# A change to a kernel

A Trainium2 kernel in raw Bass. Each change is traced through the code before it is run; then its result is given, and at the end why.

## The inputs

From the reference program:

~~~python
D_MODEL = 1024
BATCH = 1
SEQ = 256
DEPTH = 2
N_HEADS = 16
HEAD_DIM = D_MODEL // N_HEADS
N_KV_GROUPS = 4
HEADS_PER_GROUP = N_HEADS // N_KV_GROUPS
N_BRANCH = 3
CMP_LEN = 32
CMP_STRIDE = 16
CMP_HIDDEN = 4 * HEAD_DIM
SLC_LEN = 64
SLC_TOP_N = 16
WINDOW = 512
Q_BLOCK = 64
D_FF = 2816
CONV_WIDTH = 3
RMS_EPS = 1e-6
NEG_INF = -1e30
FORCE_SCORE = 1e30
CHUNK = 64
D_RWKV = D_MODEL // 2
RWKV_HEAD = 64
RWKV_HEADS = D_RWKV // RWKV_HEAD
LORA_W = 64
LORA_A = 64
LORA_V = 32
LORA_G = 160
RWKV_GN_EPS = 64e-5
D_MLSTM = D_MODEL // 2
MLSTM_HEADS = 4
MLSTM_HEAD = D_MLSTM // MLSTM_HEADS
CONV_W = 4
MLSTM_NORM_EPS = 1e-5
D_FF_2 = ((8 * D_MODEL // 3 + 255) // 256) * 256
NORM_EPS = 1e-6
HALF = 0.5
RW_SPLITS = (D_RWKV, D_RWKV, D_RWKV, LORA_W, LORA_A, LORA_G)
ML_SPLITS = (D_MLSTM, D_MLSTM, D_MLSTM, D_MLSTM, MLSTM_HEADS, MLSTM_HEADS)
N_RW_IN = 3 * D_RWKV + LORA_W + LORA_A + LORA_G
N_ML_IN = 4 * D_MLSTM + 2 * MLSTM_HEADS
N_GATE = 2 * D_MODEL
def setup_inputs(seed=0):
    out = dict(first_inputs(seed))
    for name, value in second_inputs(seed + 1).items():
        if name != "x":
            out[name + "_2"] = value
    return out
def setup_inputs(seed=0):
    import zlib
    import numpy as np
    out = dict(_drawn_inputs(seed))
    spreads = {}
    factors = {'kv_ada_b': 7.822,
     'rw_w_up_2': 3.368,
     'rw_a0_2': 4.443,
     'rw_k_k_2': 2.786,
     'rw_gn_w_2': 4.45,
     'rw_gn_b_2': 8.0,
     'vres_bias_2': 64.0,
     'ml_conv_b_2': 8.0,
     'ml_i_bias_2': 64.0,
     'ml_norm_w_2': 4.163,
     'ffn2_norm_2': 2.909,
     'vres_down_2': 8.0,
     'vres_up_2': 8.0}
    for name, (base, spread) in spreads.items():
        noise = np.random.default_rng([zlib.crc32(name.encode()), seed]).standard_normal(out[name].shape)
        drawn = base * np.exp(spread * noise) if base else spread * noise
        out[name] = jnp.asarray(drawn.astype(out[name].dtype))
    for name, factor in factors.items():
        out[name] = (out[name] * factor).astype(out[name].dtype)
    return out
~~~

## The kernel

This version passes the check below. Parts that the changes do not touch are left out, as marked.

~~~python
from contextlib import ExitStack
import numpy as np
import concourse.bass as bass
from concourse import mybir
P = 128
TOK = 256
D = 1024
KC = D // P
TILE_COLS = 256
TILE = KC * TILE_COLS
RING = 3
SLOTS = 3
HALF = TILE // 2
# ... lines 14 to 17 left out
NH, NG, DH = 16, 4, 64
N_CMP, CMP_LEN, CMP_STRIDE = 15, 32, 16
MOD_COLS = 72 + 72 + 16
ADA_TILES = MOD_COLS * P // TILE_COLS
# ... lines 22 to 55 left out
    "half": dict(update=4), "ffn": dict(tile=FFN_TILES, half=2 * FFN_TILES, front=HALVES, ffn=1, sums=1),
    "conv": dict(tile=12, half=24, front=12), "lin4": dict(tile=4, half=8, pre=1, sums=1),
    "kv": dict(tile=10, half=20, front=10), "nsa": dict(tile=5, half=10, front=5),
# ... lines 59 to 63 left out
    def __init__(self, kind, at, mod=None, gain=None, source=None, rhs=None, layer=None, riders=()):
        self.kind, self.mod, self.gain, self.source, self.rhs, self.layer = kind, mod, gain, source, rhs, layer
        self.riders = list(riders)
        self.tile, self.half, self.front = at["tile"], at["half"], at["front"]
        self.norm, self.pre, self.turn, self.sums = at["norm"], at["pre"], at["turn"], at["sums"]
        self.post, self.update, self.ffn, self.branch = at["post"], at["update"], at["ffn"], at["branch"]
        self.scaled = at["scaled"]
# ... lines 71 to 74 left out
RIDER_AT = []
# ... lines 76 to 78 left out
def make_plan():
# ... lines 80 to 86 left out
        st, weights = plan[-1], USES[kind].get("tile", 0)
        st.tiles, n = [], at["tile"]
# ... lines 89 to 98 left out
        st.ada = len(RIDER_AT)
# ... lines 100 to 116 left out
    for layer in range(2):
        add("norm", mod=None, gain=f"ffn1{layer}")
        add("ffn")
        add("half")
        add("norm", mod=None, gain=f"mix{layer}")
# ... lines 122 to 124 left out
        add("lin4", rhs="u")
        add("resid")
        add("norm", mod=None, gain=f"ffn2{layer}")
        add("ffn")
        add("half")
    add("final", mod=None, gain="final")
    return plan, at
PLAN, TOTAL = make_plan()
# ... lines 133 to 138 stand in the diff
    return 2.0 ** (-8.0 * (head + 1) / NH)
def split_halves():
    out, run = [], 0
    for st in PLAN:
        n = USES[st.kind].get("half", 0)
        out += [(st.tiles[i // 2], i % 2, run) for i in range(n)]
    return out
SPLIT = split_halves()
class Steps:
    def __init__(self, sem, names):
        self.sem, self.names, self.made = sem, names, 0
        self.value = {n: i + 1 for i, n in enumerate(names)}
    def step(self, name):
        assert self.names[self.made] == name, (name, self.names[self.made])
        self.made += 1
        return self.sem, 1
    def at(self, name):
        return self.sem, self.value[name]
# ... lines 157 to 215 left out
def rwkv_steps(l):
# ... lines 217 to 230 left out
    for lv in range(1, LEVELS):
        first, last = extra_pe.get(lv, ([], []))
        pe += [f"U{lv}_{T}" for T in halves] + first + [f"D{lv}_{T}" for T in halves]
        pe += [f"Tr{lv}_{T}" for T in halves] * (lv < LEVELS - 1) + last
        first, last = extra_act.get(lv, ([], []))
# ... lines 236 to 252 left out
def build(nc, consts_d, vecs_d, c_d, x_d, last_d, cmp_d, lora_d, weights_d, row_d, out_d):
    with ExitStack() as ctx:
        def sb(name, cols, dtype=F32):
            return ctx.enter_context(nc.sbuf_tensor(name, [P, cols], dtype))
        def sem(name):
            return ctx.enter_context(nc.semaphore(name))
        consts, vecs = sb("const_sb", NCONST), sb("vec_sb", NVEC)
        ring = [sb(f"ring{i}", TILE) for i in range(RING)]
# ... lines 261 to 267 stand in the diff
        work = sb("work", 23296)
        bank = [ctx.enter_context(nc.psum_tensor(f"bank{i}", [P, 512], F32)) for i in range(8)]
        FRONT, SPARE = (4, 5), 6
        cond = v_first
        def K(name):
            a, n = CONST[name]
            return consts[:, a:a + n]
        def V(name, i=0, n=1):
            a = VEC[name][0] + i
            return vecs[:, a:a + n]
        def tiles(t, n=KC, w=TOK):
            return t[:, :].rearrange("p (j t) -> p j t", j=n) if w is None else \
                t[:, 0:n * w].rearrange("p (j t) -> p j t", j=n)
        hi3, lo3, y3, sq3 = tiles(h_hi), tiles(h_lo), tiles(y), tiles(sq)
        rings = [r[:, :].rearrange("p (h k c) -> p h k c", h=2, k=KC) for r in ring]
        whi3, wlo3 = ([r[:, :].rearrange("p (k c) -> p k c", k=KC) for r in w] for w in (w_hi, w_lo))
        def carve(start, *dims):
            n = int(np.prod(dims))
            assert start + n <= 23296, (start, n)
            v = work[:, start:start + n]
            if len(dims) == 2:
                v = v.rearrange("p (a b) -> p a b", a=dims[0])
            if len(dims) == 3:
                v = v.rearrange("p (a b c) -> p a b c", a=dims[0], b=dims[1])
            if len(dims) == 4:
                v = v.rearrange("p (a b c d) -> p a b c d", a=dims[0], b=dims[1], c=dims[2])
            return v
        def half(b, i):
            return bank[b][:, i * TOK:(i + 1) * TOK]
        def pair(b):
            return bank[b][:, :].rearrange("p (a t) -> p a t", a=2)
        def quad(b):
# ... lines 300 to 307 stand in the diff
        c_landed = sem("c_landed")
        tile_landed = [sem(f"tile_landed{i}") for i in range(RING)]
        halves_left = sem("halves_left")
# ... lines 311 to 318 stand in the diff
        post_cols, row_saved, row_landed = sem("post_cols"), sem("row_saved"), sem("row_landed")
        cond_ready, mods_taken = sem("cond_ready"), sem("mods_taken")
        gains_ready, u_ready = sem("gains_ready"), sem("u_ready")
        row_scaled, lora_landed = sem("row_scaled"), sem("lora_landed")
        out_ready, out_stored = sem("out_ready"), sem("out_stored")
        cmp_landed = sem("cmp_landed")
        def steps(name):
            return Steps(sem(name), STEPS.get(name, []))
        conv_vec, conv_pool = steps("conv_vector"), steps("conv_pool")
        kv_pe, kv_vec, kv_act, kv_pool = (steps(f"kv_{e}") for e in ("tensor", "vector", "scalar", "pool"))
# ... lines 329 to 334 stand in the diff
        kz = carve(0, 2, NG, 2, TOK)
        vz = carve(4096, 16, 2, P)
        blocks = carve(8192, 2, 16, NG * N_CMP)
        hid = carve(10112, 2, 2, NG * N_CMP)
        w1 = carve(11496, 2, 16, 256)
        w2, hid_tok = carve(20264, 384), carve(20776, 512)
        kcz = carve(10352, NG, 2, N_CMP)
        vcz = carve(10472, NG, 2, P)
# ... lines 343 to 376 left out
        S = act_t[:, 0:256].rearrange("p (j v) -> p j v", j=4)
        small, mu_rest = sb("small", 64), sb("mu_rest", 16)
        ss, ms, rs, root_of = small[:, 48:52], small[:, 52:54], small[:, 54:56], small[:, 56:57]
# ... lines 380 to 385 left out
        def _(sp):
            sp.dma_start(cond[:, :], c_d).then_inc(c_landed, 16)
            for n in range(RING):
                sp.dma_start(ring[n][:, :], weights_d[n]).then_inc(tile_landed[n], 16)
# ... lines 390 to 392 left out
            with sp.Fori(1, N_TILES // RING) as turn:
                for n in range(RING):
                    sp.wait_ge(halves_left, turn * (2 * RING) + 2 * (n + 1 - RING))
                    sp.dma_start(ring[n][:, :], weights_d[bass.ds(turn * RING + n, 1)].rearrange("a p c -> p (a c)")
                                 ).then_inc(tile_landed[n], 16)
            for m in range(N_TILES // RING * RING, N_TILES):
                sp.wait_ge(halves_left, 2 * (m + 1 - RING))
                sp.dma_start(ring[m % RING][:, :], weights_d[m]).then_inc(tile_landed[m % RING], 16)
# ... lines 401 to 406 left out
        def _(pe):
            def tile_wait(n, turn=0):
                pe.wait_ge(tile_landed[n % RING], (turn + (n // RING + 1)) * 16)
            def front_wait(f, extra=0):
                if isinstance(extra, int) and f + extra < 2:
                    return
                pe.wait_ge(front_taken, extra + (f - 1))
            def mm(out, lhsT, rhs, start, stop, skip=False):
                return nc.tensor.matmul(out, lhsT, rhs, start=start, stop=stop, skip_group_check=skip)
            def mm3(out, w_hi_, w_lo_, a_hi, a_lo, start, stop, skip=False):
                mm(out, w_hi_, a_hi, start, False, skip)
                mm(out, w_hi_, a_lo, False, False, skip)
                return mm(out, w_lo_, a_hi, False, stop, skip)
            def half_wait(q, extra=0):
                n, c, _ = SPLIT[q]
                pe.wait_ge(halves_left, extra + (2 * n + c + 1))
            def keep_clock(b, n):
                for _ in range(n):
                    mm(bank[b][:, 0:P], K("ones"), K("ident"), True, True)
            def turn(st):
                if st.turn == 0:
                    pe.wait_ge(consts_landed, 16)
                if st.mod == (1, 1):
# ... lines 430 to 447 stand in the diff
                    ins = mm3(bank[b][:, :], a_hi[:, t], a_lo[:, t], w_hi[w][:, c], w_lo[w][:, c], start, stop)
# ... lines 449 to 466 stand in the diff
                    w = (q + i) % SLOTS
                    for k in range(KC):
                        ins = mm3(half(FRONT[f % 2], i), whi3[w][:, k, :], wlo3[w][:, k, :], hi3[:, k, :], lo3[:, k, :],
                                  k == 0, k == KC - 1)
                    ins.then_inc(half_used, 1)
            def down(st, q, hh, turn=0):
                half_wait(q, turn * 6)
                pe.wait_ge(hidden_ready, turn * 2 + (HALVES * st.ffn + hh + 1))
                a = slice(hh % 2 * TOK, (hh % 2 + 1) * TOK)
                spread(q % SLOTS, act_hi[:, a], act_lo[:, a], hh == 0, hh == HALVES - 1).then_inc(half_used, 1)
            def ffn(st):
                q = st.half
                gate_up(st, q, 0, first=True)
# ... lines 480 to 488 left out
                    pattern(0)
                    with pe.Fori(0, FFN_STEPS - 2) as turn:
                        pattern(1, turn)
                gate_up(st, q + 6 * FFN_STEPS - 4, HALVES - 1)
                down(st, q + 6 * FFN_STEPS - 2, HALVES - 2)
                down(st, q + 6 * FFN_STEPS - 1, HALVES - 1)
            def linear(st, n_tiles, wait=None, first=0):
# ... lines 496 to 508 stand in the diff
            def token_major(st, n_tiles, cols, first):
                for t in range(first, first + n_tiles):
                    f = st.front + t
                    front_wait(f)
                    for i in range(-(-cols // P)):
                        q = st.half + 2 * t + i
                        half_wait(q)
                        w, n = q % SLOTS, min(cols, P)
                        for c in range(2):
                            ts = slice(c * P, (c + 1) * P)
                            for k in range(KC):
                                if cols < P and c == 1 and k == KC - 1:
                                    half_wait(q + 1)
                                ins = mm3(half(FRONT[f % 2], c)[:, i * P:i * P + n], hi3[:, k, ts], lo3[:, k, ts],
                                          whi3[w][:, k, 0:n], wlo3[w][:, k, 0:n], k == 0, k == KC - 1)
                        ins.then_inc(half_used, 1 if cols > P else 2)
            def out_linear(st):
                for k in range(KC):
                    q = st.half + k
                    half_wait(q)
                    pe.wait_ge(h_ready, 8 * st.pre + k + 1)
                    spread(q % SLOTS, hi3[:, k, :], lo3[:, k, :], k == 0, k == KC - 1).then_inc(half_used, 1)
            def wait_h(st):
                return lambda k: pe.wait_ge(h_ready, 8 * st.pre - 8 + k + 1)
            def kv(st):
# ... lines 534 to 558 left out
            def nsa(st):
# ... lines 560 to 579 left out
                def turn(u):
# ... lines 581 to 588 left out
                    ins.then_inc(*at_pe.step(f"turned{u}"))
# ... lines 590 to 614 left out
                        ins = nc.tensor.transpose(quad(2 + i % 2)[0:N_CMP, m, :], pc[:, qt, 4 * q4 + m, :], K("ident"))
# ... lines 616 to 622 left out
            def lin_half(st, t, c, wait=None, last=False, ks=range(KC)):
                f, q = st.front + t, st.half + 2 * t + c
                if c == 0 and 0 in ks:
                    front_wait(f)
                half_wait(q)
                w = q % SLOTS
                for k in ks:
                    if wait:
                        wait(k)
                    if last and k == KC - 1:
                        half_wait(q + 1)
                    ins = mm3(half(FRONT[f % 2], c), whi3[w][:, k, :], wlo3[w][:, k, :], hi3[:, k, :], lo3[:, k, :],
                              k == 0, k == KC - 1)
                if KC - 1 in ks:
                    ins.then_inc(half_used, 2 if last else 1)
            def tok_half(st, t, i):
                f, q = st.front + t, st.half + 2 * t + i
                if i == 0:
                    front_wait(f)
                half_wait(q)
# ... lines 643 to 648 left out
                ins.then_inc(half_used, 1)
            def branch_half(st, t, i):
                f, q = st.front + t + i, st.half + 2 * t + i
                front_wait(f)
                half_wait(q)
# ... lines 654 to 658 left out
                ins.then_inc(half_used, 1)
            def mix(st):
# ... lines 661 to 664 left out
                        ins = nc.tensor.transpose(bank[7][:, c * P:(c + 1) * P], rows[:, 0, c * P:(c + 1) * P], K("ident"))
# ... lines 666 to 687 left out
                def m_sums(p):
                    b = 2 if p == 0 else 0
                    pe.wait_ge(*(M.act.at("em_copy") if p == 0 else M.vec.at("gap7")))
                    if p == 0:
                        pe.wait_ge(front_taken, st.front + 7)
# ... lines 693 to 711 left out
                def low(slot, rhs, name):
                    for j in range(4):
                        ins = mm(half(6 + j // 2, j % 2), lora[:, slot, j * P:(j + 1) * P], rhs, True, True)
                    return ins.then_inc(*R.pe.step(name))
# ... lines 716 to 723 left out
                def r_g():
                    pe.wait_ge(*R.act.at("a"))
                    pe.wait_ge(*R.vec.at("lora_tail"))
                    for j in range(4):
                        mm(half(6 + j // 2, j % 2), lora[:, 2, j * P:(j + 1) * P], lora_in[:, 1, :], True, False)
                        ins = mm(half(6 + j // 2, j % 2), lora[:, 3, j * P:(j + 1) * P], lora_in[:, 2, :], False, True)
                    ins.then_inc(*R.pe.step("g"))
                def r_vg():
                    pe.wait_ge(*R.act.at("g_taken1"))
                    low(3, lora_in[:, 3, :], "vg")
                def r_kk():
                    pe.wait_ge(*R.act.at("kk_sq"))
                    pe.wait_ge(*M.vec.at("centred1"))
                    for j in range(4):
                        ins = mm(half(j // 2, j % 2), K("blk"), e2[:, j, :], True, True)
                    ins.then_inc(*R.pe.step("kk_norm"))
                def r_rk():
                    pe.wait_ge(*M.act.at("var_ln1"))
                    pe.wait_ge(*R.vec.at("rk3"))
# ... lines 743 to 750 stand in the diff
                lin_half(st, 2, 1)
                m_rows()
                lin_half(st, 3, 0)
                m_em()
                lin_half(st, 3, 1)
                lin_half(st, 4, 0)
                lin_half(st, 4, 1)
                tok_half(st, 5, 0)
# ... lines 759 to 762 left out
                lin_half(st, 7, 0)
# ... lines 764 to 813 left out
                def turned_tokens(i, T, b):
# ... lines 815 to 818 left out
                    ins.then_inc(*R.pe.step(f"turned{i}_{T}"))
# ... lines 820 to 845 left out
                pe.wait_ge(front_taken, st.front + 24)
# ... lines 847 to 964 left out
        def _(act):
            def fn(out, in_, f, bias=0.0, scale=1.0, **kw):
                return nc.scalar.activation(out, in_, f, bias=bias, scale=scale, **kw)
            at_half = [0, 0]
            def hi(q, turn=0):
                n, c, _ = SPLIT[q]
                act.wait_ge(tile_landed[n % RING], turn * 16 + (n // RING + 1) * 16)
                if not (isinstance(turn, int) and q < SLOTS):
                    act.wait_ge(half_used, turn * 6 + (q + 1 - SLOTS))
                fn(w_hi[q % SLOTS][:, :], ring[n % RING][:, c * HALF:(c + 1) * HALF], ACT.Copy).then_inc(hi_ready, 1)
            def advance(to):
                while at_half[0] <= to and at_half[0] < N_HALVES and SPLIT[at_half[0]][2] == at_half[1]:
                    hi(at_half[0])
                    at_half[0] += 1
            def open_run():
# ... lines 980 to 985 stand in the diff
                if p >= 2:
                    act.wait_ge(squares_ready, 4 * st.norm + p - 1)
                fn(piece(sq, 2 + p % 2), src, ACT.Square, accum_out=ss[:, p:p + 1]).then_inc(squares_ready, 1)
            def root(st, t):
                act.wait_ge(inv_ready, 2 * st.norm + t + 1)
                fn(rs[:, t:t + 1], ms[:, t:t + 1], ACT.Sqrt, scale=float(D)).then_inc(root_ready, 1)
            def x_wait(st):
                def wait(p):
                    if st.x_from is None:
                        act.wait_ge(x_landed, 16)
                    else:
                        act.wait_ge(x_ready, st.update - 4 + p + 1)
                return wait
            def norm(st):
                open_run()
                if st.norm:
                    advance(st.half + 1)
                ready = x_wait(st)
                for p in range(4):
                    ready(p)
# ... lines 1006 to 1028 stand in the diff
                            continue
                    ins.then_inc(h_hi_ready, 1)
            def final(st):
                ready = x_wait(st)
                for p in range(4):
                    ready(p)
                    square(st, p, piece(x, p))
# ... lines 1036 to 1041 stand in the diff
                    if p == 2:
                        root(st, 0)
                root(st, 1)
            def parts(st, src, wait):
                for j in range(KC):
                    wait(j)
                    fn(hi3[:, j, :], src(j), ACT.Copy).then_inc(h_hi_ready, 1)
            def ffn(st):
                q = st.half
                def gate(hh, j, turn=0):
                    f = st.front + hh
                    act.wait_ge(half_used, turn * 6 + (q + j + 1))
                    if not (isinstance(turn, int) and f < 2):
                        act.wait_ge(front_taken, turn * 2 + (f - 1))
# ... lines 1056 to 1078 left out
            def nsa(st):
                advance(st.half + 3)
                act.wait_ge(*kv_pe.at("hidden"))
                fn(hid_tok[0:NG * N_CMP, :], bank[7][0:NG * N_CMP, :], ACT.Gelu_apprx_tanh).then_inc(*kv_act.step("gelu"))
                advance(st.half + 9)
                act.wait_ge(half_used, st.half + 10)
                act.wait_ge(front_taken, st.front + 4)
                fn(gate_tok[:, :, :], pair(FRONT[(st.front + 4) % 2])[:, :, 0:3 * NH], ACT.Sigmoid
                   ).then_inc(front_taken, 1)
# ... lines 1088 to 1090 left out
                def exps(u):
                    nk = (u // 2 % 2 + 1) * P
                    act.wait_ge(*at_vec.at(f"max{u}"))
                    for br in range(2):
                        nc.scalar.activation(s_buf[u % 3][:, br, 0:nk], s_buf[u % 3][:, br, 0:nk], ACT.Exp,
                                             bias=at_small[:, 2 * (u % 2) + br:2 * (u % 2) + br + 1], scale=1.0,
                                             accum_out=at_small[:, 8 + 2 * (u % 2) + br:8 + 2 * (u % 2) + br + 1]
                                             ).then_inc(*at_act.step(f"exp{u}_{br}"))
                def copy(u):
                    qt = u // 2 % 2
                    act.wait_ge(*at_pe.at(f"turned{u}"))
# ... lines 1102 to 1105 left out
                    fn(o, a, ACT.Copy).then_inc(*at_act.step(f"pt{u}"))
# ... lines 1107 to 1111 left out
            def mix(st):
# ... lines 1113 to 1116 left out
                def scaled(t, out, scale, bias=None):
                    f = st.front + t
                    act.wait_ge(half_used, st.half + 2 * t + 2)
                    for c, o in enumerate(out):
                        ins = fn(o, half(FRONT[f % 2], c), ACT.Identity, scale=scale[c], bias=bias[c] if bias else 0.0)
                    ins.then_inc(row_scaled, 1)
# ... lines 1123 to 1128 left out
                def silu(p):
                    act.wait_ge(front_taken, st.front + p + 2)
                    fn(qk[:, 2 * p:2 * p + 2, :], qk[:, 2 * p:2 * p + 2, :], ACT.Silu).then_inc(*M.act.step(f"silu{p}"))
                def take(t, out, f, step=None):
                    n = st.front + t
                    act.wait_ge(half_used, st.half + 2 * t + 2)
                    act.wait_ge(front_taken, n)
                    ins = fn(out, pair(FRONT[n % 2]), f)
                    ins.then_inc(front_taken, 1)
# ... lines 1138 to 1150 left out
                fn(rt[:, 2, :], rt[:, 2, :], ACT.Ln, bias=1.0).then_inc(*M.act.step("ln_f"))
# ... lines 1152 to 1156 left out
                fn(rows[64:68, 2, :], rt[:, 4, :], ACT.Exp, scale=-1.0).then_inc(*M.act.step("em_row"))
# ... lines 1158 to 1181 left out
                act.wait_ge(front_taken, st.front + 8)
                fn(small[:, 0:1], m_o[:, 1, 0:1], ACT.Copy).then_inc(*M.act.step("sig_o0"))
                go(20)
                take(8, m_o[:, 2:4, :], ACT.Sigmoid)
                act.wait_ge(front_taken, st.front + 9)
                fn(small[:, 0:1], m_o[:, 3, 0:1], ACT.Copy).then_inc(*M.act.step("sig_o1"))
# ... lines 1188 to 1191 left out
                act.wait_ge(front_taken, st.front + 10)
# ... lines 1193 to 1256 left out
                fn(e8[:, :, :], e5[:, :, :], ACT.Exp, scale=-EXP_MINUS_HALF).then_inc(*R.act.step("E"))
# ... lines 1258 to 1260 left out
                fn(y_hi[:, :, :], y_b[:, :, :], ACT.Copy).then_inc(*M.act.step("yb_hi"))
# ... lines 1262 to 1268 left out
                def tokens(i, T, b):
                    act.wait_ge(*R.pe.at(f"turned{i}_{T}"))
                    fn(flat(tok[i], T), bank[b][:, :], ACT.Copy).then_inc(*R.act.step(f"tok{i}_{T}"))
                def flat(t, T):
                    return t[:, 2 * T:2 * T + 2].rearrange("p c j t -> p (c j t)")
                def a_v(T):
                    act.wait_ge(*R.pe.at(f"AV_{T}"))
                    fn(flat(av, T), bank[4 + T][:, :], ACT.Copy).then_inc(*R.act.step(f"AV_{T}"))
                for i in range(4):
                    tokens(i, 0, 4 + i)
                for T in range(2):
                    act.wait_ge(*R.pe.at(f"X0t_{T}"))
                    fn(flat(X, T), bank[1 + 2 * T][:, :], ACT.Copy).then_inc(*R.act.step(f"X0_{T}"))
                for lv in range(1, LEVELS - 1):
# ... lines 1283 to 1287 left out
                    for T in range(2):
                        act.wait_ge(*R.pe.at(f"Tr{lv}_{T}"))
                        fn(flat(X_t, T), bank[1 + 2 * T][:, :], ACT.Copy).then_inc(*R.act.step(f"Xt{lv}_{T}"))
# ... lines 1291 to 1295 left out
                for T in range(2):
                    act.wait_ge(*R.pe.at(f"W_{T}"))
                    fn(flat(wneg, T), bank[4 + T][:, :], ACT.Copy, scale=-1.0).then_inc(*R.act.step(f"W_{T}"))
                    act.wait_ge(*R.pe.at(f"XK_{T}"))
                    fn(flat(xkt, T), bank[2 * T][:, :], ACT.Copy).then_inc(*R.act.step(f"XK_{T}"))
            def gates(st, R):
                def take(t):
                    f = st.front + t
                    act.wait_ge(half_used, st.half + 2 * t + 2)
                    fn(sgate[:, 2 * t:2 * t + 2, :], pair(FRONT[f % 2]), ACT.Sigmoid).then_inc(front_taken, 1)
# ... lines 1306 to 1324 left out
                fn(y_hi[:, :, :], y_a[:, :, :], ACT.Copy).then_inc(*R.act.step("ya_hi"))
# ... lines 1326 to 1332 left out
            for st in PLAN:
# ... lines 1334 to 1343 left out
                elif st.kind == "lin4":
                    if st.rhs == "conv_y":
                        act.wait_ge(half_used, st.half)
# ... lines 1347 to 1349 left out
                    else:
                        act.wait_ge(half_used, st.half - 4)
                        for j in range(KC):
                            act.wait_ge(u_ready, 4 * st.branch - 4 + j // 2 + 1)
                            fn(hi3[:, j, :], u[:, j, :], ACT.Copy).then_inc(h_hi_ready, 1)
# ... lines 1355 to 1369 left out
        def _(pool):
# ... lines 1371 to 1381 left out
            for st in PLAN:
# ... lines 1383 to 1392 left out
                elif st.kind == "lin4" and st.rhs == "conv_y":
                    pool.wait_ge(half_used, st.half)
# ... lines 1395 to 1399 left out
                elif st.kind == "mix":
# ... lines 1401 to 1404 left out
                    pool.wait_ge(h_ready, 8 * st.pre)
                    nc.gpsimd.memset(S[:, :, :], 0.0).then_inc(*R.pool.step("S0"))
        @block.vector
        def _(dve):
            tt, ts_, stt = nc.vector.tensor_tensor, nc.vector.tensor_scalar, nc.vector.scalar_tensor_tensor
            cp = nc.vector.tensor_copy
            at_half = [0, SPLIT[0][2]]
            GROUPS = [0, 0, 0]
            def lo(q, turn=0):
                n, c, _ = SPLIT[q]
# ... lines 1415 to 1420 stand in the diff
                    n, c, _ = SPLIT[at_half[0]]
                    while c and n + 1 in RIDER_OF:
                        n += 1
                        modulate(n)
                    at_half[0] += 1
            def modulate(n):
                a = RIDER_OF[n]
                w = ring[n % RING][:, :].rearrange("p (g k) -> p g k", g=2)
                dve.wait_ge(tile_landed[n % RING], (n // RING + 1) * 16)
                if a:
                    dve.wait_ge(halves_left, 2 * (RIDER_AT[a - 1] + 1))
                for g in range(2):
                    col = ADA_COL[a] + g
# ... lines 1434 to 1436 left out
                ins.then_inc(halves_left, 2)
                if a % 4 == 3:
                    finish_group(ADA_COL[a - 3], n)
            def finish_group(c0, n):
                dve.wait_ge(halves_left, 2 * (n + 1))
# ... lines 1442 to 1444 left out
                tt(m, m, V("mod_b", c0, 8), ALU.add).then_inc(mods_taken, 1)
                GROUPS[0] += 1
                dve.wait_ge(mods_taken, GROUPS[0])
                q, what = (6, (c0 - 144) // 8) if c0 >= 144 else (c0 // 24, c0 // 8 % 3)
                if what == 1:
                    g = V("kv_norm", 0, 8) if q == 6 else V("norm_g", 16 * q, 8)
                    stt(out=pre_gain[:, 8 * q:8 * q + 8], in0=m, scalar=1.0, in1=g, op0=ALU.add, op1=ALU.mult
                        ).then_inc(gains_ready, 1)
                    GROUPS[1] += 1
                    dve.wait_ge(gains_ready, GROUPS[1])
                if what == 2:
                    stt(out=post_gain[:, 8 * q:8 * q + 8], in0=m, scalar=1.0 if q % 3 == 1 else 0.5,
                        in1=V("norm_g", 16 * q + 8, 8), op0=ALU.mult, op1=ALU.mult).then_inc(post_cols, 1)
            def ada(st):
                dve.wait_ge(cond_ready, 1)
                for n in RIDER_AT[:st.ada]:
                    modulate(n)
# ... lines 1462 to 1467 stand in the diff
            def inverse(st, t):
                dve.wait_ge(squares_ready, 4 * st.norm + 2 * t + 2)
                ts_(ms[:, t:t + 1], ss[:, 2 * t:2 * t + 1], ss[:, 2 * t + 1:2 * t + 2], D * RMS_EPS, ALU.add, ALU.add
# ... lines 1471 to 1504 stand in the diff
                    bank_wait(st, p)
                    tt(piece(y, p), bank[p][:, :], piece(row, p % 2), ALU.mult).then_inc(z_ready, 1)
                    if p == 2:
                        inverse(st, 0)
                for p in range(4):
                    dve.wait_ge(z_ready, 4 * st.post + p + 1)
                    dve.wait_ge(root_ready, 2 * st.norm + p // 2 + 1)
                    stt(out=piece(x, p), in0=piece(y, p), scalar=rs[:, p // 2:p // 2 + 1], in1=piece(x, p),
                        op0=ALU.mult, op1=ALU.add).then_inc(x_ready, 1)
                    if p == 0:
                        inverse(st, 1)
            def final(st):
                for t in range(2):
                    inverse(st, t)
                dve.wait_ge(row_landed, 16 * 7)
                for p in range(4):
                    dve.wait_ge(root_ready, 2 * st.norm + p // 2 + 1)
                    stt(out=piece(y, p), in0=piece(x, p), scalar=rs[:, p // 2:p // 2 + 1], in1=piece(row, p % 2),
                        op0=ALU.mult, op1=ALU.mult).then_inc(out_ready, 1)
            def parts(st, src, first=0, last=KC):
                for j in range(first, last):
                    dve.wait_ge(h_hi_ready, 8 * st.pre + j + 1)
                    tt(lo3[:, j, :], src(j), hi3[:, j, :].bitcast(F32), ALU.subtract).then_inc(h_ready, 1)
            def take(st, t, out, n=2):
                f = st.front + t
                advance(st.half + 2 * t + 3)
                dve.wait_ge(half_used, st.half + 2 * t + 2)
                cp(out, pair(FRONT[f % 2])[:, 0:n, :]).then_inc(front_taken, 1)
            def ffn(st):
                q = st.half
                def gated(hh, turn=0, slot_free=None):
# ... lines 1536 to 1538 left out
                    tt(act_t[:, a], silu_t[:, (f % 2) * TOK:(f % 2 + 1) * TOK], half(FRONT[f % 2], 1), ALU.mult
                       ).then_inc(front_taken, 1)
                    if slot_free is not None:
                        dve.wait_ge(half_used, turn * 6 + slot_free)
                    dve.wait_ge(front_taken, turn * 2 + (f + 1))
                    cp(act_hi[:, a], act_t[:, a]).then_inc(hidden_hi, 1)
                    dve.wait_ge(hidden_hi, turn * 2 + (h + 1))
                    tt(act_lo[:, a], act_t[:, a], act_hi[:, a].bitcast(F32), ALU.subtract).then_inc(hidden_ready, 1)
# ... lines 1547 to 1568 left out
            def bank_wait(st, p):
                if p < 3:
                    dve.wait_ge(y_sums, 3 * st.sums - 3 + p + 1)
                else:
                    dve.wait_ge(half_used, st.half)
# ... lines 1574 to 1578 left out
            def resid(st):
                for p in range(4):
                    bank_wait(st, p)
                    tt(piece(x, p), bank[p][:, :], piece(x, p), ALU.add).then_inc(x_ready, 1)
# ... lines 1583 to 1600 left out
            def conv(st):
                dve.wait_ge(*conv_pool.at("pad"))
                for t in range(12):
                    p, g = t // 3, t % 3
                    take(st, t, conv_z[:, 8 * g + 2 * p:8 * g + 2 * p + 2, :])
                    if g == 2 and p < 3:
                        dve.wait_ge(front_taken, st.front + t + 1)
                        conv_rows(p)
            def kv(st):
                for t in range(4):
                    f, s = st.front + t, t // 2
                    advance(st.half + 2 * t + 3)
                    dve.wait_ge(half_used, st.half + 2 * t + 2)
# ... lines 1614 to 1624 left out
                    ins.then_inc(front_taken, 1)
                dve.wait_ge(front_taken, st.front + 4)
                cp(small[:, 0:1], V("pos")).then_inc(*kv_vec.step("blocks"))
                dve.wait_ge(*kv_pool.at("zero"))
                for t in range(4):
                    f, br = st.front + 4 + t, t // 2
                    advance(st.half + 2 * (4 + t) + 3)
                    dve.wait_ge(half_used, st.half + 2 * (4 + t) + 2)
# ... lines 1633 to 1636 left out
                    ins.then_inc(front_taken, 1)
                for br in range(2):
                    f = st.front + 8 + br
                    advance(st.half + 2 * (8 + br) + 3)
                    dve.wait_ge(half_used, st.half + 2 * (8 + br) + 2)
# ... lines 1642 to 1646 left out
                    ins.then_inc(front_taken, 1)
            def again(st):
                advance(st.half + 1)
                dve.wait_ge(half_used, st.half)
# ... lines 1651 to 1662 left out
            def nsa(st):
# ... lines 1664 to 1709 left out
                def first(u):
# ... lines 1711 to 2115 left out
def constant_array():
# ... lines 2117 to 2127 left out
    for lv in range(LEVELS):
        b = 1 << lv
        first, second = (s, u) if lv == 0 else (u, s)
# ... lines 2131 to 2169 left out
def weight_tiles(a):
# ... lines 2171 to 2208 left out
    kv = a["kv_w"].reshape(D, 3, 2, NG * DH)
# ... lines 2210 to 2271 left out
~~~

## The check

Each version is built for the chip and then run in the instruction-level simulator with its race detector on. The run must end, and the outputs must be finite and agree with the reference within bounds. A version can fail by a data race, a semaphore race, a deadlock, NaN or inf, wrong values, a read of memory that it has not written, or a refusal by the build. The simulator fills memory that was never written with NaN and refuses most reads of bytes that still belong to an earlier tile.

## Change 1, to the kernel above

~~~diff
--- before.py
+++ after.py
@@ -133,6 +133,7 @@
 N_TILES = TOTAL["tile"]
 N_HALVES = TOTAL["half"]
 ADA_COL = [2 * i for i in range(36)] + [144 + 2 * i for i in range(8)] + [72 + 2 * i for i in range(36)]
+GROUPS_MADE = [ADA_COL[4 * i] for i in range(ADA_TILES // 4)]
 RIDER_OF = {n: a for a, n in enumerate(RIDER_AT)}
 assert len(RIDER_AT) == ADA_TILES
 def slope(head):
@@ -261,7 +262,7 @@
         w_hi, w_lo = ([sb(f"w_{e}{i}", HALF, F32R) for i in range(SLOTS)] for e in ("hi", "lo"))
         h_hi, h_lo = sb("h_hi", KC * TOK, F32R), sb("h_lo", KC * TOK, F32R)
         x, y, sq = sb("x", KC * TOK), sb("y", KC * TOK), sb("sq", KC * TOK)
-        act_t, silu_t, diag = sb("act_t", 2 * TOK), sb("silu_t", 2 * TOK), sb("diag", 2 * P)
+        act_t, silu_t = sb("act_t", 2 * TOK), sb("silu_t", 2 * TOK)
         act_hi, act_lo = sb("act_hi", 2 * TOK, F32R), sb("act_lo", 2 * TOK, F32R)
         mods, pre_gain, post_gain = sb("mods", MOD_COLS), sb("pre_gain", 56), sb("post_gain", 48)
         v_first = sb("v_first", 4 * TOK)
@@ -300,8 +301,12 @@
             return bank[b][:, :].rearrange("p (a t) -> p a t", a=4)
         def piece(t, p):
             return t[:, p * 512:(p + 1) * 512]
-        def chunk(j):
-            return bank[j % 4][:, j // 4 * TOK:(j // 4 + 1) * TOK]
+        def chunk(st, j):
+            if j < 4:
+                return half(j, 0)
+            return half(6 if j < 6 else FRONT[(st.front + 1) % 2] if st.mod == (1, 1) else 7, j % 2)
+        def chunk_turned(st, j):
+            return 8 * st.turn + (j + 1 if j < 4 else 6 if j < 6 else 8)
         def mod_col(layer, sub, what):
             return 72 * layer + 24 * sub + 8 * what
         consts_landed, vecs_landed, x_landed = sem("consts_landed"), sem("vecs_landed"), sem("x_landed")
@@ -311,8 +316,10 @@
         hi_ready, half_used = sem("hi_ready"), sem("half_used")
         front_taken, silu_ready = sem("front_taken"), sem("silu_ready")
         hidden_hi, hidden_ready = sem("hidden_hi"), sem("hidden_ready")
+        h_full = sem("h_full")
+        x_scaled = [sem(f"x_scaled{t}") for t in range(2)]
         squares_ready, meansq_ready, inv_ready = sem("squares_ready"), sem("meansq_ready"), sem("inv_ready")
-        root_ready, diag_ready, turned = sem("root_ready"), sem("diag_ready"), sem("turned")
+        root_ready, turned = sem("root_ready"), sem("turned")
         z_ready = sem("z_ready")
         h_scaled, h_hi_ready, h_ready = sem("h_scaled"), sem("h_hi_ready"), sem("h_ready")
         y_sums, x_ready = sem("y_sums"), sem("x_ready")
@@ -329,6 +336,7 @@
         at_pe, at_vec, at_act, at_pool = (steps(f"attention_{e}") for e in ("tensor", "vector", "scalar", "pool"))
         ML = [Engines(steps, f"mlstm{l}") for l in range(2)]
         RW = [Engines(steps, f"rwkv{l}") for l in range(2)]
+        xs = carve(23296 - 2048, 4, 512)
         conv_z = carve(0, 24, TOK)
         conv_v = carve(6144, 8, ZW)
         conv_y = carve(6144 + 8 * ZW, 8, TOK)
@@ -430,18 +438,15 @@
                     compress()
                 else:
                     keep_clock(SPARE, KEEP_BEFORE.get(st.x_from, 0))
-                for j, t in ([(j, 0) for j in range(4)] + [(j, 1) for j in range(4)]
-                             + [(j, t) for j in range(4, KC) for t in range(2)]):
-                    if j == 0:
-                        pe.wait_ge(diag_ready, 2 * st.turn + t + 1)
-                    if j >= 4 and t == 0 and st.mod is None:
-                        pe.wait_ge(h_ready, 8 * st.pre + j - 3)
-                    elif j >= 4 and t == 0:
-                        pe.wait_ge(h_scaled, 8 * st.scaled + j - 3)
-                    ins = mm(chunk(j)[:, t * P:(t + 1) * P], x[:, t * D + j * P:t * D + (j + 1) * P],
-                             diag[:, t * P:(t + 1) * P], True, True)
-                    if t == 1:
-                        ins.then_inc(turned, 1)
+                pe.wait_ge(front_taken, st.front) if st.front else None
+                for o in range(2):
+                    for t in range(2):
+                        pe.wait_ge(x_scaled[t], 2 * st.turn + o + 1)
+                        for j in range(4 * o, 4 * o + 4):
+                            ins = nc.tensor.transpose(chunk(st, j)[:, t * P:(t + 1) * P],
+                                                      xs[:, 2 * t + o, j % 4 * P:(j % 4 + 1) * P], K("ident"))
+                            if t == 1:
+                                ins.then_inc(turned, 1)
             def spread(w, a_hi, a_lo, start, stop):
                 for b in range(4):
                     t, c = slice(b // 2 * P, (b // 2 + 1) * P), slice(b % 2 * 512, (b % 2 + 1) * 512)
@@ -449,18 +454,20 @@
                     if stop and b < 3:
                         ins.then_inc(y_sums, 1)
                 return ins
+            def first_tile(q, f, wait):
+                half_wait(q + 1)
+                for k in range(KC):
+                    wait(k)
+                    for i in range(2):
+                        w = (q + i) % SLOTS
+                        ins = mm3(half(FRONT[f % 2], i), whi3[w][:, k, :], wlo3[w][:, k, :], hi3[:, k, :],
+                                  lo3[:, k, :], k == 0 and i == 0, k == KC - 1, True)
+                ins.then_inc(half_used, 2)
             def gate_up(st, q, hh, turn=0, first=False):
                 f = st.front + hh
                 front_wait(f, turn * 2)
                 if first:
-                    half_wait(q + 1)
-                    for k in range(KC):
-                        pe.wait_ge(h_ready, 8 * st.pre - 8 + k + 1)
-                        for i in range(2):
-                            w = (q + i) % SLOTS
-                            ins = mm3(half(FRONT[f % 2], i), whi3[w][:, k, :], wlo3[w][:, k, :], hi3[:, k, :],
-                                      lo3[:, k, :], k == 0 and i == 0, k == KC - 1, True)
-                    ins.then_inc(half_used, 2)
+                    first_tile(q, f, wait_h(st))
                     return
                 for i in range(2):
                     half_wait(q + i, turn * 6)
@@ -496,13 +503,14 @@
                 for t in range(first, first + n_tiles):
                     f = st.front + t
                     front_wait(f)
+                    if t == first and wait:
+                        first_tile(st.half + 2 * t, f, wait)
+                        continue
                     for c in range(2):
                         q = st.half + 2 * t + c
                         half_wait(q)
                         w = q % SLOTS
                         for k in range(KC):
-                            if t == first and c == 0 and wait:
-                                wait(k)
                             ins = mm3(half(FRONT[f % 2], c), whi3[w][:, k, :], wlo3[w][:, k, :], hi3[:, k, :],
                                       lo3[:, k, :], k == 0, k == KC - 1)
                         ins.then_inc(half_used, 1)
@@ -743,8 +751,8 @@
                     for j in range(4):
                         ins = mm(half(2 + j // 2, j % 2), K("blk"), e8[:, j, :], True, True)
                     ins.then_inc(*R.pe.step("rk_sum"))
-                lin_half(st, 0, 0, wait_h(st))
-                lin_half(st, 0, 1)
+                front_wait(st.front)
+                first_tile(st.half, st.front, wait_h(st))
                 lin_half(st, 1, 0)
                 lin_half(st, 1, 1)
                 lin_half(st, 2, 0)
@@ -980,6 +988,9 @@
                 if at_half[0] < N_HALVES and SPLIT[at_half[0]][2] != at_half[1]:
                     act.wait_ge(halves_left, 2 * SPLIT[at_half[0]][0])
                     at_half[1] = SPLIT[at_half[0]][2]
+            def gain_count(c):
+                return sum((g - 144) // 8 == 1 if g >= 144 else g // 8 % 3 == 1
+                           for g in GROUPS_MADE[:GROUPS_MADE.index(c) + 1])
             def root_table():
                 fn(root_of, K("ones")[:, 0:1], ACT.Sqrt)
             def square(st, p, src):
@@ -1006,23 +1017,33 @@
                     square(st, p, piece(x, p))
                 for t in range(2):
                     root(st, t)
-                    act.wait_ge(root_ready, 2 * st.norm + t + 1)
-                    fn(diag[:, t * P:(t + 1) * P], K("ident"), ACT.Identity, scale=rs[:, t:t + 1]
-                       ).then_inc(diag_ready, 1)
+                    if t == 0:
+                        act.wait_ge(root_ready, 2 * st.norm + 1)
+                    fn(xs[:, t, :], piece(x, t), ACT.Identity, scale=rs[:, 0:1]).then_inc(x_scaled[0], 1)
                 parts_of_h(st)
             def again(st):
                 advance(st.half + 1)
                 act.wait_ge(half_used, st.half)
                 parts_of_h(st)
             def parts_of_h(st):
+                if st.mod is not None:
+                    q = 6 if st.mod == "kv" else 3 * st.mod[0] + st.mod[1]
+                    sh = mod_col(*st.mod, 0) if st.mod != "kv" else 144
+                    act.wait_ge(mods_taken, GROUPS_MADE.index(sh) + 1)
+                    act.wait_ge(gains_ready, gain_count(sh + 8))
                 for j in range(KC):
+                    if st.kind == "norm":
+                        act.wait_ge(turned, chunk_turned(st, j))
                     if st.mod is None:
-                        act.wait_ge(turned, 8 * st.turn + j + 1)
-                        ins = fn(hi3[:, j, :], chunk(j), ACT.Identity, scale=V(st.gain, j))
+                        ins = fn(hi3[:, j, :], chunk(st, j), ACT.Identity, scale=V(st.gain, j))
                     else:
-                        shift = mod_col(*st.mod, 0) if st.mod != "kv" else 144
-                        act.wait_ge(h_scaled, 8 * st.scaled + j + 1)
-                        ins = fn(hi3[:, j, :], y3[:, j, :], ACT.Identity, bias=mods[:, shift + j:shift + j + 1])
+                        scale, bias = pre_gain[:, 8 * q + j:8 * q + j + 1], mods[:, sh + j:sh + j + 1]
+                        if j % 2:
+                            ins = fn(hi3[:, j, :], chunk(st, j), ACT.Identity, scale=scale, bias=bias)
+                        else:
+                            fn(y3[:, j, :], chunk(st, j), ACT.Identity, scale=scale, bias=bias).then_inc(h_full, 1)
+                            act.wait_ge(h_full, 4 * st.scaled + j // 2 + 1)
+                            ins = fn(hi3[:, j, :], y3[:, j, :], ACT.Copy)
                         if j == (5 if st.pre else 1):
                             ins.then_inc(h_hi_ready, 1)
                             advance(st.half + (2 if st.pre else 1))
@@ -1036,6 +1057,7 @@
                 for t in range(2):
                     root(st, t)
             def post(st):
+                advance(st.half + 1)
                 for p in range(4):
                     act.wait_ge(z_ready, 4 * st.post + p + 1)
                     square(st, p, bank[p][:, :])
@@ -1415,6 +1437,16 @@
                 dve.wait_ge(hi_ready, turn * 6 + (q + 1))
                 tt(w_lo[q % SLOTS][:, :], ring[n % RING][:, c * HALF:(c + 1) * HALF], w_hi[q % SLOTS][:, :].bitcast(F32),
                    ALU.subtract).then_inc(halves_left, 1)
+            def lo_part(q, i):
+                n, c, _ = SPLIT[q]
+                if i == 0:
+                    dve.wait_ge(hi_ready, q + 1)
+                o = slice(i * HALF // 2, (i + 1) * HALF // 2)
+                r = slice(c * HALF + i * HALF // 2, c * HALF + (i + 1) * HALF // 2)
+                ins = tt(w_lo[q % SLOTS][:, o], ring[n % RING][:, r], w_hi[q % SLOTS][:, o].bitcast(F32), ALU.subtract)
+                if i:
+                    ins.then_inc(halves_left, 1)
+                    at_half[0] += 1
             def advance(to):
                 while at_half[0] <= to and at_half[0] < N_HALVES and SPLIT[at_half[0]][2] == at_half[1]:
                     lo(at_half[0])
@@ -1462,6 +1494,8 @@
                     if n == RIDER_AT[st.ada - 3]:
                         for t in range(2):
                             inverse(PLAN[1], t)
+                    if n == RIDER_AT[st.ada - 2]:
+                        second_scaled(PLAN[1])
             def open_run():
                 if at_half[0] < N_HALVES:
                     at_half[1] = SPLIT[at_half[0]][2]
@@ -1471,34 +1505,44 @@
                     ).then_inc(meansq_ready, 1)
                 dve.wait_ge(meansq_ready, 2 * st.norm + t + 1)
                 nc.vector.reciprocal(ms[:, t:t + 1], ms[:, t:t + 1]).then_inc(inv_ready, 1)
+            def second_scaled(st):
+                dve.wait_ge(root_ready, 2 * st.norm + 2)
+                for o in range(2):
+                    ts_(xs[:, 2 + o, :], piece(x, 2 + o), rs[:, 1:2], None, ALU.mult).then_inc(x_scaled[1], 1)
             def norm(st):
                 if st.norm:
-                    for t in range(2):
-                        inverse(st, t)
                     open_run()
-                    advance(st.half + 1)
+                    advance(st.half)
+                    inverse(st, 0)
+                    lo_part(st.half + 1, 0)
+                    inverse(st, 1)
+                    second_scaled(st)
+                    lo_part(st.half + 1, 1)
                 if st.mod is None:
                     for j in range(KC):
                         dve.wait_ge(h_hi_ready, 8 * st.pre + j + 1)
-                        stt(out=lo3[:, j, :], in0=chunk(j), scalar=V(st.gain, j), in1=hi3[:, j, :].bitcast(F32),
+                        stt(out=lo3[:, j, :], in0=chunk(st, j), scalar=V(st.gain, j), in1=hi3[:, j, :].bitcast(F32),
                             op0=ALU.mult, op1=ALU.subtract).then_inc(h_ready, 1)
                     return
                 scaled_parts(st)
             def scaled_parts(st):
                 q = 6 if st.mod == "kv" else 3 * st.mod[0] + st.mod[1]
                 sh = mod_col(*st.mod, 0) if st.mod != "kv" else 144
-                for j in range(KC + 2):
-                    if j == 3 and st.pre == 0:
+                for j in range(KC):
+                    if j == 1 and st.pre == 0:
                         advance(st.half + 1)
-                    if j < KC:
+                    if j % 2:
                         if st.kind == "norm":
-                            dve.wait_ge(turned, 8 * st.turn + j + 1)
-                        ts_(y3[:, j, :], chunk(j), pre_gain[:, 8 * q + j:8 * q + j + 1], None, ALU.mult
+                            dve.wait_ge(turned, chunk_turned(st, j))
+                        ts_(y3[:, j, :], chunk(st, j), pre_gain[:, 8 * q + j:8 * q + j + 1], None, ALU.mult
                             ).then_inc(h_scaled, 1)
-                    if j >= 2:
-                        dve.wait_ge(h_hi_ready, 8 * st.pre + j - 1)
-                        stt(out=lo3[:, j - 2, :], in0=y3[:, j - 2, :], scalar=mods[:, sh + j - 2:sh + j - 1],
-                            in1=hi3[:, j - 2, :].bitcast(F32), op0=ALU.add, op1=ALU.subtract).then_inc(h_ready, 1)
+                    dve.wait_ge(h_hi_ready, 8 * st.pre + j + 1)
+                    if j % 2:
+                        dve.wait_ge(h_scaled, 4 * st.scaled + j // 2 + 1)
+                        stt(out=lo3[:, j, :], in0=y3[:, j, :], scalar=mods[:, sh + j:sh + j + 1],
+                            in1=hi3[:, j, :].bitcast(F32), op0=ALU.add, op1=ALU.subtract).then_inc(h_ready, 1)
+                    else:
+                        tt(lo3[:, j, :], y3[:, j, :], hi3[:, j, :].bitcast(F32), ALU.subtract).then_inc(h_ready, 1)
             def post(st):
                 dve.wait_ge(row_landed, 16 * (st.post + 1))
                 for p in range(4):
~~~

### Trace

1. Hunks in order.
 - `GROUPS_MADE`: the first columns of 20 ada groups.
 - `diag` is dropped.
 - `chunk(st, j)` moves to banks 0-3 (half 0), 6, and 7 or a FRONT bank. `chunk_turned` gives `turned` counts.
 - Semaphores `h_full` and `x_scaled[0..1]` are added, `diag_ready` removed.
 - `xs` is carved at work columns 21248..23296.
 - PE `turn`: transposes of `xs` replace matmuls by `diag`.
 - `first_tile` is factored out and used in `gate_up`, `linear` and mix.
 - ACT: `gain_count`, two `xs` writes, `parts_of_h` reading PSUM, `advance` in `post`.
 - DVE: `lo_part`, `second_scaled`, reordered `norm`, `scaled_parts` split by parity.

2. Group counts. `finish_group(ADA_COL[a - 3], n)` runs when `a % 4 == 3`, so group i starts at `ADA_COL[4*i]`, as `GROUPS_MADE` lists: 0, 8, ..., 64, 144, 152, 72, .... `mods_taken` rises once per group. For mod (0,0), `sh`=0: the wait is `mods_taken` 1, and `gain_count(8)` counts group 8 only, giving 1. For kv, `sh`=144 is index 9, so 10. The what==1 test is the same arithmetic as in `finish_group`. The counts agree.

3. Transpose data. `piece(x, 2t+o)` is x columns t*1024+o*512 onward. Chunk j has o=j//4 and offset j%4*128, so `xs[:, 2*t + o, j % 4 * P:...]` is feature chunk j of token block t. ACT scales pieces 0 and 1 by `rs[:,0:1]`, DVE pieces 2 and 3 by `rs[:,1:2]`. The values equal the former product by a diagonal. All operands are F32, and `ts_` keeps a form already in use.

4. `x_scaled` counts. Each of the two semaphores rises by 2 per turn. PE waits 2*turn+o+1: 1 and 2 on the first, 3 and 4 on the second. ACT writes `xs[:,0]`, does `root(st,1)`, then writes `xs[:,1]`; both need only `rs[:,0]`, covered by the wait `root_ready, 2 * st.norm + 1`. DVE waits `root_ready` 2*norm+2. One engine feeds each semaphore, so no other increment can satisfy a wait.

5. `turned`. With t=0 first in each o, increments 1..4 belong to chunks 0..3 and 5..8 to chunks 4..7. `chunk_turned` gives j+1 for j<4, 6 for chunks 4 and 5, 8 for 6 and 7. Readers of shared bank 6 or 7 therefore start after PE has written both its chunks. The removed `h_ready`/`h_scaled` waits kept PE from writing half 1 of banks 0-3 beside readers; PE no longer writes those halves here, so nothing needs them for that purpose.

6. Does bank choice clash on PE? For mod (1,1) bank 7 is read later by `Gelu_apprx_tanh`, so chunks 6 and 7 use FRONT[(front+1)%2]. PE waits `front_taken, st.front`, so the earlier occupant was taken. The first tile uses the other FRONT bank, and `first_tile` waits for all eight k; by then DVE has finished every `lo3`, so tile front+1 may overwrite the chunks. Whether nsa passes a wait to `linear` is in left-out lines. `keep_clock` writes bank 6 ahead of the transposes on the same queue.

7. `xs` storage. It ends exactly at 23296. `hid_tok` is 20776..21288, overlapping `xs[:,0,0:40]`. ACT writes `xs` there in norm (1,1) and `hid_tok` later in nsa. Between them ACT waits `turned` 8*turn+8 for chunk 7, so PE has read `xs`. `w1` ends at 19688 and `w2` at 20648. Further work carvings in lines 343 to 376 are left out. A rewrite of `xs` in the next norm follows `turned` and the whole layer.

8. Parity walk, norm with mod. j=0: ACT reads chunk 0 into y3 and raises `h_full` to 4*scaled+1, waits for it, copies to hi3; DVE waits `h_hi_ready` and subtracts. j=1: ACT writes hi3 from chunk 1; DVE writes y3 = chunk*gain, waits `h_scaled` 4*scaled+1, then subtracts hi from y3+shift. j=7: both counts reach 4*scaled+4. Each stage adds four to `h_scaled` and four to `h_full`, matching. Pre-0: ACT issues its hi halves after j=1; DVE's `advance` before its own j=1 waits on those, and ACT at j=1 needs only `turned` and the gains. No cycle.

9. Do ACT and DVE read one bank at once? For odd j ACT's Identity and DVE's `ts_` both read chunk j with no order. With mod None, DVE reading chunk 4 can meet ACT reading chunk 5 in bank 6. The Trainium skill's PSUM page says a ScalarE read with a VectorE read of the same bank and quadrant collides on the chip. The old mod-None path ordered chunk j+4 behind `h_ready` j+1, so it is no precedent. The bytes are only read, so no value depends on order; whether the race detector reports a read against a read is not settled by printed lines. This stays the main risk.

10. `first_tile`. `start` is true only at k=0, i=0; on trn2 it clears the bank's bits, and i=1's first product finds them clear and overwrites, as the old first tile of `gate_up` did. It adds 2 to `half_used`. Could that starve the queue? Half q+1 needs hi with `half_used` >= q-1, met by the previous stage. Half q+3 needs q+1, met when the first tile ends, and the tile needs only q and q+1. In mix, `front_wait(st.front)` replaces the one in `lin_half`.

11. `lo_part`. HALF is 1024, so slices are 0..512 and 512..1024; the increment is on the second, making `halves_left` rise once. The slot's old reader is ordered through hi's `half_used` wait. Two suspicions: `at_half` must equal st.half+1 after `advance(st.half)`, and the rider loop of `advance` is skipped for this c=1 half. Norms follow `spread` stages without a `take`, and a `take` is what runs two halves ahead; the DVE advances in ffn and lin4 are left out. Rider positions (lines 89 to 98) are left out as well. No printed line shows a rider behind a first tile.

12. `advance(st.half + 1)` in ACT `post`: hi(half+1) waits `half_used` half-1, which PE reaches from the earlier down work, independent of ACT's squares. DVE `norm` now calls `advance(st.half)` before `inverse`, and ACT issues both hi halves before its squares. In `ada`, `inverse` comes at rider ada-3 and `second_scaled` at ada-2; ACT's squares and roots need no DVE work beyond the inverses. No cycle.

13. y3 even columns are now written by ACT. `post` reads y before `x_ready`, which ACT awaited. For `again`, ACT's wait `half_used, st.half` follows PE's use of every `h_ready`, so earlier y3 reads are done. `again` reads the same banks 0-3, 6 and 7 when neither stage is mod (1,1).

14. Weighing: counts, data and ordering close in the printed code. The riskiest new access is the unordered pair of PSUM reads on odd chunks, ordered against PE writes by `chunk_turned`; next comes the rider loop absent from `lo_part`. Neither becomes a fault on the printed lines, so the forecast is a pass, with a bank conflict as the likeliest alternative.

Verdict before the run: it passes the check (chance of passing: 64 in 100).

### Result

The version failed with a data race.

~~~text
PsumBankConflict: PSUM bank conflict (core 0): DVE READ(bank3) and the earlier Activation READ(bank3) both use PSUM bank 3, partitions 0-31, and nothing orders them: the earlier instruction is Activation instruction #18 and engine DVE is only synchronized with Activation instructions through #17.
Prior Instruction I-15781 : ACT Activation wait:S[turned]>=4 out=[dt.float32r@h_hi_set+768:[[2048, 128], [1, 256]]] in=[dt.float32@bank3_set:[[512, 128], [1, 256]], dt.float32@mods_set+3:[[160, 128], [1, 1]], dt.float32@pre_gain_set+3:[[56, 128], [1, 1]], 0] func=ActivationFunctionType.Identity  update:S[h_hi_ready]++1
Current Instruction I-19119 : DVE TensorScalarPtr wait:S[turned]>=4 out=[dt.float32@y_set+768:[[2048, 128], [1, 256]]] in=[dt.float32@bank3_set:[[512, 128], [1, 256]], dt.float32@pre_gain_set+3:[[56, 128], [1, 1]]] op0=AluOpType.mult reverse0=False op1=AluOpType.bypass reverse1=False apply_transpose=False is_tensor_scalar_addr=False is_scalar_tensor_tensor=False is_tensor_tensor_scan=False negate_second_output=False  update:S[h_scaled]++1
~~~

## Trying a fix

Step 9 found it: the message's bank3 reads are chunk 3, read by ACT's `Identity` and DVE's `ts_`, both only behind `turned` 4. DVE must wait on `h_hi_ready` first. The mod-None pairs in banks 6 and 7 need ACT's odd read counted too.

~~~diff
--- before.py
+++ after.py
@@ -1521,5 +1521,5 @@
                 if st.mod is None:
                     for j in range(KC):
-                        dve.wait_ge(h_hi_ready, 8 * st.pre + j + 1)
+                        dve.wait_ge(h_hi_ready, 8 * st.pre + (j + 1 if j < 4 else j // 2 * 2 + 2))
                         stt(out=lo3[:, j, :], in0=chunk(st, j), scalar=V(st.gain, j), in1=hi3[:, j, :].bitcast(F32),
                             op0=ALU.mult, op1=ALU.subtract).then_inc(h_ready, 1)
@@ -1532,4 +1532,5 @@
                     if j == 1 and st.pre == 0:
                         advance(st.half + 1)
+                    dve.wait_ge(h_hi_ready, 8 * st.pre + j + 1)
                     if j % 2:
                         if st.kind == "norm":
@@ -1537,5 +1538,4 @@
                         ts_(y3[:, j, :], chunk(st, j), pre_gain[:, 8 * q + j:8 * q + j + 1], None, ALU.mult
                             ).then_inc(h_scaled, 1)
-                    dve.wait_ge(h_hi_ready, 8 * st.pre + j + 1)
                     if j % 2:
                         dve.wait_ge(h_scaled, 4 * st.scaled + j // 2 + 1)
~~~

Each odd DVE read now follows ACT's read of that chunk and of its even neighbour; mod-None reads of chunks 4 to 7 follow both ACT reads of their bank. ACT raises these counts without waiting for the DVE work they delay, so no cycle appears, and no count or space changes. The remaining risk is a hidden fault: unprinted work carvings over `xs`, a rider behind `lo_part`, or another use of banks 6 and 7. Chance of passing: 77 in 100.

The patched version passed the check.

The run confirms that ordering DVE's reads behind ACT's satisfies the check; the patched version was not run on a chip. The patch cures the fault, at the cost of the overlap of DVE's odd multiplies with ACT's reads of the same chunks. The mod-None hunk follows from the same rule, but no run tested it alone. The printed lines of the change show no further pair to mend.

## Why change 1 failed

The deciding rule is in the Trainium skill's PSUM page and the message: two engines that access one bank and quadrant at the same time collide, reads included, so the accesses need an order. Before the change, DVE alone read the modulated chunks and ACT read y3 after `h_scaled`. With mod None, neighbouring chunks lay in different banks, and DVE read a chunk only after ACT had. On hardware the fault shows when the reads overlap: `PSUM_COLLISION`, and the colliding readers mostly get wrong data.

The trace in hindsight. Step 9 found the exact pair: "ACT's Identity and DVE's `ts_` both read chunk j with no order". It then let it go with "no value depends on order" and "whether the race detector reports a read against a read is not settled". The first is false by the page it cited: colliding ScalarE and VectorE reads mostly return wrong data. The second was true of the printed check, which names a data race and says nothing of two reads; the run answered it. Step 14 repeated the error: it rightly said that `chunk_turned` orders the pair against PE writes, yet it held that ordering closes and that no fault follows on the printed lines.

Step 9 was likely also too broad: when `st.pre` is 0, the `advance` of step 8 makes DVE wait for halves that ACT issues after its own j=1, so j=3 is the first open pair.

Its second suspicion, chunk 4 against chunk 5 in bank 6 with mod None, was real by the same rule, though no run showed it failing. In the patched version DVE's reads of chunks 4 and 5 wait for `h_hi_ready` 6 above `8 * st.pre`, and those of chunks 6 and 7 for 8 above it.

To carry over. When a change lets ScalarE read a PSUM bank that VectorE also reads, look for a wait, or a chain of waits, that orders one engine's read after the other's. A shared wait on the TensorE producer does not order them, and reads by the two engines on one bank and quadrant collide when they overlap in time.
